# A change to a kernel

A Trainium2 kernel in Tile for eight cores. Each change is traced through the code before it is run; then its result is given, and at the end why.

## The inputs

From the reference program:

~~~python
D_MODEL = 1024
BATCH = 1
SEQ = 256
DEPTH = 2
D_CONV = D_MODEL
CONV_GROUPS = 8
SHORT_CONV_K = 3
D_RNN = D_MODEL
RNN_HEADS = 4
RNN_HEAD_DIM = D_RNN // RNN_HEADS
RNN_CONV_K = 4
LRU_C = 8.0
N_BRANCH = 2
D_FF = 2816
D_IN = 3 * D_CONV + 2 * D_RNN + N_BRANCH * D_MODEL
SPLITS = (D_CONV, 2 * D_CONV, 3 * D_CONV, 3 * D_CONV + D_RNN, 3 * D_CONV + 2 * D_RNN)
ALPHA = (2.0 * DEPTH) ** 0.25
BETA = (8.0 * DEPTH) ** -0.25
LN_EPS = 1e-5
kernel_name = "hybrid_shortconv_rglru_macaron_deepnorm"
_drawn_inputs = setup_float32
def setup_float32(seed: int = 0) -> dict:
    key = jax.random.key(0)
    ks = jax.random.split(key, 20)
    f32 = jnp.float32
    nrm = lambda k, shape, scale: jax.random.normal(k, shape, f32) * scale
    x = jax.random.normal(ks[0], (BATCH, SEQ, D_MODEL), f32)
    w_in = nrm(ks[1], (DEPTH, D_MODEL, D_IN), D_MODEL ** -0.5)
    b_merge = nrm(ks[2], (DEPTH, N_BRANCH * D_MODEL), 0.1)
    sc_w = nrm(ks[3], (DEPTH, SHORT_CONV_K, D_CONV), SHORT_CONV_K ** -0.5)
    rc_w = nrm(ks[4], (DEPTH, RNN_CONV_K, D_RNN), RNN_CONV_K ** -0.5)
    rc_b = nrm(ks[5], (DEPTH, D_RNN), 0.02)
    rg_w = nrm(ks[6], (DEPTH, 2, RNN_HEADS, RNN_HEAD_DIM, RNN_HEAD_DIM), RNN_HEAD_DIM ** -0.5)
    rg_b = nrm(ks[7], (DEPTH, 2, D_RNN), 0.1)
    u = jax.random.uniform(ks[8], (DEPTH, D_RNN), f32, 0.9, 0.999)
    s_a = u ** (1.0 / LRU_C)
    a_param = jnp.log(s_a) - jnp.log1p(-s_a)
    w_out_conv = nrm(ks[9], (DEPTH, D_CONV, D_MODEL), D_CONV ** -0.5)
    w_out_rnn = nrm(ks[10], (DEPTH, D_RNN, D_MODEL), D_RNN ** -0.5)
    w_o = nrm(ks[11], (DEPTH, D_MODEL, D_MODEL), BETA * D_MODEL ** -0.5)
    ffn_w1 = nrm(ks[12], (DEPTH, 2, D_MODEL, 2 * D_FF), D_MODEL ** -0.5)
    ffn_w2 = nrm(ks[13], (DEPTH, 2, D_FF, D_MODEL), BETA * D_FF ** -0.5)
    ln_g = 1.0 + nrm(ks[14], (DEPTH, 3, D_MODEL), 0.02)
    ln_b = nrm(ks[15], (DEPTH, 3, D_MODEL), 0.02)
    return {"x": x, "w_in": w_in, "b_merge": b_merge, "sc_w": sc_w, "rc_w": rc_w,
            "rc_b": rc_b, "rg_w": rg_w, "rg_b": rg_b, "a_param": a_param,
            "w_out_conv": w_out_conv, "w_out_rnn": w_out_rnn, "w_o": w_o,
            "ffn_w1": ffn_w1, "ffn_w2": ffn_w2, "ln_g": ln_g, "ln_b": ln_b}
def setup_float32(seed=0):
    import zlib
    import numpy as np
    out = dict(_drawn_inputs(seed))
    spreads = {}
    factors = {'b_merge': 5.035, 'rc_b': 3.927, 'rg_b': 8.0}
    for name, (base, spread) in spreads.items():
        noise = np.random.default_rng([zlib.crc32(name.encode()), seed]).standard_normal(out[name].shape)
        drawn = base * np.exp(spread * noise) if base else spread * noise
        out[name] = __import__('jax').numpy.asarray(drawn.astype(out[name].dtype))
    for name, factor in factors.items():
        out[name] = (out[name] * factor).astype(out[name].dtype)
    return out
def setup_inputs():
    return {k: jnp.asarray(v).astype(jnp.bfloat16) for k, v in setup_float32(0).items()}
~~~

## The kernel

This version passes the check below.

~~~python
from concourse import mybir, bass
from concourse.masks import make_identity
BF = mybir.dt.bfloat16
F32 = mybir.dt.float32
I32 = mybir.dt.int32
ALU = mybir.AluOpType
AF = mybir.ActivationFunctionType
ALL = ("core_a", "core_b", "hbm")
PAIR = ("core_a", "core_b")
G8 = [list(range(8))]
D = 1024
DFF = 2816
FS = DFF // 8
ALPHA = 4.0 ** 0.25
EPS = 1e-5
ALPHA_HI = 1.4140625
MAGIC = float(0x5F3759DF)
C0, C1, C2 = 1.87661283, -1.25212918, 0.37551654
MM = 62
LV = 127
LEAD = 1700
class Mark:
    def __init__(self, eng, fl):
        self.eng, self.fl = eng, fl
    def __getattr__(self, name):
        f = getattr(self.eng, name)
        def call(*a, **k):
            i = f(*a, **k)
            if self.fl.on:
                self.fl.marks.append((self.fl.end, i))
            return i
        return call
class Flow:
    def __init__(self):
        self.free = {}
        self.procs = []
        self.ev = {}
        self.n = 0
        self.cur = None
        self.fill = None
        self.on = False
        self.end = 0.0
        self.marks = []
        self.resv = {}
    def spawn(self, gen, vt=0.0, prio=0, h=None):
        self.n += 1
        p = [vt, prio, self.n, gen, None, h if h is not None else (self.cur[5] if self.cur else 0)]
        self.procs.append(p)
        c = self.cur
        self._advance(p)
        self.cur = c
    def _advance(self, p):
        self.cur = p
        try:
            p[4] = next(p[3])
        except StopIteration:
            self.procs.remove(p)
    def fire(self, name, delay=0.0):
        self.ev[name] = self.cur[0] + delay
    def run(self):
        while self.procs:
            best = None
            for p in self.procs:
                r = p[4]
                if r[0] == "wait":
                    if r[1] not in self.ev:
                        continue
                    start = max(p[0], self.ev[r[1]])
                else:
                    start = max(p[0], self.free.get(r[0], 0.0))
                    if r[0] == "DMA" and len(r) > 3:
                        for t in sorted(self.resv.values()):
                            if start + r[1] > t and start < t + 700:
                                start = t + 730
                key = (start, p[1], p[0], p[2])
                if best is None or key < best[0]:
                    best = (key, start, p)
            assert best is not None, [p[4] for p in self.procs]
            _, start, p = best
            r = p[4]
            if r[0] == "wait":
                p[0] = start
            else:
                eng, dur = r[0], r[1]
                self.start = start
                if eng == "PE" and self.fill:
                    self.fill(self.free.get("PE", 0.0), start, dur)
                self.free[eng] = self.end = start + dur
                p[0] = start + (r[2] if len(r) > 2 else dur + 200)
            self._advance(p)
def input_shard_spec():
    return {
        "sc_w": (None, None, ALL),
        "rc_w": (None, None, PAIR),
        "rc_b": (None, PAIR),
        "rg_w": (None, None, PAIR, None, "hbm"),
        "rg_b": (None, None, ALL),
        "a_param": (None, ALL),
        "w_out_conv": (None, None, ALL),
        "w_out_rnn": (None, None, ALL),
        "w_o": (None, ALL, None),
        "ffn_w2": (None, None, ALL, None),
    }
def kernel(tc, ins, outs):
    nc = tc.nc
    out = outs[0]
    pid = nc.sync.partition_id()
    vpid = nc.vector.partition_id()
    gpid = nc.gpsimd.partition_id()
    fl = Flow()
    V, S, P, T = Mark(nc.vector, fl), Mark(nc.scalar, fl), nc.gpsimd, Mark(nc.tensor, fl)
    Sync = mybir.DependencyInfo(mybir.DependencyClass.Sync, mybir.DependencyReason.DATA)
    E = mybir.EngineType
    with tc.sbuf_pool(name="w", bufs=1) as wp, tc.sbuf_pool(name="act", bufs=2) as ap, tc.psum_pool(
        name="ps", bufs=7
    ) as pp, tc.psum_pool(name="warm", bufs=1) as warmp, tc.manual_schedule(engines={E.PE, E.Activation, E.DVE, E.Pool, E.SP}):
        def bank(shape, dt=F32):
            return pp.tile(shape, dt, name="ps", tag="ps")
        wz = wp.tile([128, 512], BF, name="wz")
        V.memset(wz[:], 0.0)
        wps = warmp.tile([128, 512], F32, name="wps")
        cols = []
        def keep_warm(free, start, dur):
            t = free
            while t + 260 < start - 500:
                if sum(n for at, n in cols if at > t - 3400) < 3600:
                    nc.tensor.matmul(wps[:], wz[:, 0:128], wz[:], start=True, stop=True)
                    cols.append((t, 512))
                t += 260
            cols.append((start + dur / 2, dur / MM * 128))
        mm = T.matmul
        xtok = [ap.tile([128, D], BF, name=f"xtok{h}", tag="asrc", bufs=3) for h in (0, 1)]
        xin = ins["x"][0].rearrange("(h p) f -> p h f", p=128)
        nc.sync.dma_start(out=xtok[0][:], in_=xin[:, 0])
        apar = wp.tile([2, 128], BF, name="apar")
        nc.scalar.dma_start(out=apar[:], in_=ins["a_param"][:, :])
        nc.scalar.dma_start(out=xtok[1][:], in_=xin[:, 1])
        ident = wp.tile([128, 128], BF, name="ident")
        make_identity(nc, ident[:])
        ones = wp.tile([128, 128], BF, name="ones")
        V.memset(ones[:], 1.0 / D)
        al = wp.tile([128, 2, 128], BF, name="al")
        ahi = ALPHA_HI
        V.tensor_scalar(al[:, 0], ident[:], ahi, None, ALU.mult)
        V.tensor_scalar(al[:, 1], ident[:], ALPHA - ahi, None, ALU.mult)
        prm1 = wp.tile([96, 128], BF, name="prm1")
        prm2 = wp.tile([36, 128], BF, name="prm2")
        P.memset(prm2[:], 0.0)
        nc.gpsimd.dma_start(out=prm1[0:48], in_=ins["ln_g"].rearrange("l i (t p) -> (l i t) p", p=128))
        nc.gpsimd.dma_start(out=prm1[48:96], in_=ins["ln_b"].rearrange("l i (t p) -> (l i t) p", p=128))
        nc.gpsimd.dma_start(out=prm2[0:16], in_=ins["rc_w"].rearrange("l i (t p) -> (l i t) p", p=128))
        nc.gpsimd.dma_start(out=prm2[16:20], in_=ins["rc_b"].rearrange("l (t p) -> (l t) p", p=128))
        nc.gpsimd.dma_start(out=prm2[20:26], in_=ins["sc_w"].rearrange("l i p -> (l i) p"))
        nc.gpsimd.dma_start(out=prm2[28:32], in_=ins["rg_b"].rearrange("l g p -> (l g) p"))
        nc.gpsimd.dma_start(
            out=prm2[32:36],
            in_=ins["b_merge"].rearrange("l (g c) -> (l g) c", g=2)[:, bass.ds(gpid * 128, 128)],
        )
        W1, W2, WIN, RG, WOC, WOR, WO = {}, {}, {}, {}, {}, {}, {}
        for l in (0, 1):
            for s in (0, 1):
                W1[l, s] = wp.tile([128, 2, 8, FS], BF, name=f"w1_{l}{s}")
                W2[l, s] = wp.tile([128, 3, D], BF, name=f"w2_{l}{s}")
                V.memset(W2[l, s][0:32, 2, :], 0.0)
        def load(dur, name, dst, src):
            yield "DMA", dur, dur, 1
            i = nc.sync.dma_start(out=dst, in_=src)
            best = None
            for m in reversed(fl.marks):
                if fl.start > 9000 and m[0] <= fl.start - LEAD and (best is None or m[0] > best[0]):
                    best = m
            if best is not None:
                tc.add_manual_dep(i.ins, best[1].ins.name, Sync, reason="pace")
            if name is not None:
                fl.fire(name, 2000)
        def load_ffn(l, s):
            src = ins["ffn_w1"][l, s].rearrange("(k p) c -> p k c", p=128)
            for gu in (0, 1):
                for k in (0, 4):
                    yield from load(
                        1100,
                        ("w1", l, s, gu) if k else None,
                        W1[l, s][:, gu, k : k + 4, :],
                        src[:, k : k + 4, bass.ds(pid * FS + gu * DFF, FS)],
                    )
            src2 = ins["ffn_w2"][l, s]
            yield from load(
                1590, None, W2[l, s][:, 0:2, :], src2[0:256].rearrange("(k p) c -> p k c", p=128)
            )
            yield from load(600, ("w2", l, s), W2[l, s][32:128, 2, :], src2[256:352])
        def load_mix(l):
            src = ins["w_in"][l].rearrange("(k p) c -> p k c", p=128)
            seg = {}
            WIN[l] = seg
            xr = wp.tile([128, 8, 256], BF, name=f"wxr{l}")
            seg["xe"], seg["xo"] = xr[:, :, 0:128], xr[:, :, 128:256]
            for k in (0, 4):
                yield from load(
                    800,
                    ("xe", l) if k else None,
                    xr[:, k : k + 4, :],
                    src[:, k : k + 4, bass.ds((pid // 2) * 256 + 3 * D, 256)],
                )
            fl.fire(("xo", l), 2000)
            RG[l] = wp.tile([128, 2, 2, 128], BF, name=f"rg{l}")
            for g in (0, 1):
                yield from load(
                    370, ("rg", l) if g else None, RG[l][:, g], ins["rg_w"][l, g, 0].rearrange("(k p) c -> p k c", p=128)
                )
            for n, o in (("c", D), ("v", 2 * D), ("b", 0), ("y", 4 * D), ("ga", 5 * D), ("gb", 6 * D)):
                t = wp.tile([128, 8, 128], BF, name=f"w{n}{l}")
                seg[n] = t[:]
                for k in (0, 4):
                    yield from load(
                        730,
                        (n, l) if k else None,
                        t[:, k : k + 4, :],
                        src[:, k : k + 4, bass.ds(pid * 128 + o, 128)],
                    )
            WOC[l] = wp.tile([128, 8, 128], BF, name=f"woc{l}")
            yield from load(1460, ("woc", l), WOC[l][:], ins["w_out_conv"][l].rearrange("(k p) c -> p k c", p=128))
            WOR[l] = wp.tile([128, 8, 128], BF, name=f"wor{l}")
            yield from load(1460, ("wor", l), WOR[l][:], ins["w_out_rnn"][l].rearrange("(k p) c -> p k c", p=128))
            WO[l] = wp.tile([128, D], BF, name=f"wo{l}")
            yield from load(760, ("wo", l), WO[l][:], ins["w_o"][l])
        def loader():
            yield from load_ffn(0, 0)
            yield from load_mix(0)
            yield from load_ffn(0, 1)
            yield from load_ffn(1, 0)
            yield from load_mix(1)
            yield from load_ffn(1, 1)
        A2A, AGX, UA, UB = {}, {}, {}, {}
        for h in (0, 1):
            UA[h] = wp.tile([128, 8, 128], BF, name=f"ua{h}")
            UB[h] = wp.tile([128, 8, 128], BF, name=f"ub{h}")
            for s in (0, 1, 2):
                A2A[s, h] = wp.tile([128, 8, 128], BF, name=f"a2a{s}{h}")
                AGX[s, h] = wp.tile([128, 8, 128], BF, name=f"agx{s}{h}")
        shared = [t[:] for d in (A2A, AGX, UA, UB) for t in d.values()]
        sp = wp.tile([128, 2], F32, name="sp")
        tw = wp.tile([128, 1], F32, name="tw")
        for _ in range(5):
            T.matmul(wps[:], wz[:, 0:128], wz[:], start=True, stop=True)
        pap = bank([128, 2], BF)
        T.transpose(pap[:], apar[:], ident[0:2, 0:2])
        S.activation(sp[:], pap[:], AF.Softplus, scale=-1.0)
        S.activation(tw[:], sp[:, 0:1], AF.Tanh)
        cp4 = wp.tile([128, 2], F32, name="cp4")
        cm4 = wp.tile([128, 2], F32, name="cm4")
        cm8 = wp.tile([128, 2], F32, name="cm8")
        P.tensor_scalar(cp4[:], sp[:], 4.0, None, ALU.mult)
        P.tensor_scalar(cm4[:], sp[:], -4.0, None, ALU.mult)
        P.tensor_scalar(cm8[:], sp[:], -8.0, None, ALU.mult)
        X, XHL = {}, {}
        lnp = wp.tile([128, 2, 2, 3, 8], F32, name="lnp")
        chp = wp.tile([128, 36], F32, name="chp")
        hb = wp.tile([128, 8], F32, name="hb")
        DSC = {l: wp.tile([128, 3, 128], BF, name=f"dsc{l}") for l in (0, 1)}
        DRC = {l: wp.tile([128, 2, 4, 128], BF, name=f"drc{l}") for l in (0, 1)}
        CV = {l: wp.tile([128, 2 + 256], BF, name=f"cv{l}") for l in (0, 1)}
        XB = {l: wp.tile([128, 2, 3 + 256], BF, name=f"xb{l}") for l in (0, 1)}
        for l in (0, 1):
            V.memset(CV[l][:, 0:2], 0.0)
            V.memset(XB[l][:, :, 0:3], 0.0)
        def start(h):
            yield "PE", 500, 800
            pt = bank([128, 8, 128], BF)
            for f in range(8):
                T.transpose(pt[:, f, :], xtok[h][:, f * 128 : (f + 1) * 128], ident[:])
            xg = wp.tile([128, 8, 8, 16], BF, name=f"x0_{h}")
            e = "V" if h == 0 else "ACT"
            yield e, 1100
            (V.tensor_copy if h == 0 else S.copy)(
                xg[:].rearrange("p r f j -> p f r j"), pt[:].rearrange("p f (r j) -> p f r j", j=16)
            )
            X[h] = xg[:].rearrange("p r f j -> p r (f j)")
            fl.spawn(start_res(h), fl.cur[0])
            yield from half(h)
        def start_res(h):
            yield "V", 200
            xa = ap.tile([128, 128], BF, name="xb", tag="xb", bufs=4)
            V.tensor_copy(xa[:], X[h][:, bass.ds(vpid, 1), :].rearrange("p a f -> p (a f)"))
            XHL[h] = (xa[:], None)
        def params():
            yield "PE", 250, 500
            pt = bank([128, 128], BF)
            T.transpose(pt[:, 0:36], prm2[:], ident[0:36, 0:36])
            pt1 = bank([128, 128], BF)
            T.transpose(pt1[:, 0:96], prm1[:], ident[0:96, 0:96])
            yield "V", 350
            V.tensor_copy(chp[:], pt[:, 0:36])
            V.tensor_copy(lnp[:].rearrange("p a l i t -> p (a l i t)"), pt1[:, 0:96])
            V.tensor_scalar(hb[:], chp[:, 28:36], 0.5, None, ALU.mult)
            fl.spawn(diags(), fl.cur[0])
        def diags():
            for l in (0, 1):
                if l:
                    yield "wait", ("ua", 0, 0)
                for t in (0, 1):
                    yield "POOL", 1300
                    w = chp[:, l * 8 + t : l * 8 + t + 7 : 2].unsqueeze(2).to_broadcast([128, 4, 128])
                    P.tensor_tensor(DRC[l][:, t], ident[:].unsqueeze(1).to_broadcast([128, 4, 128]), w, ALU.mult)
                if l == 0:
                    fl.fire("par")
                yield "POOL", 1000
                w = chp[:, 20 + l * 3 : 23 + l * 3].unsqueeze(2).to_broadcast([128, 3, 128])
                P.tensor_tensor(DSC[l][:], ident[:].unsqueeze(1).to_broadcast([128, 3, 128]), w, ALU.mult)
        cm = tc.collective(replica_groups=G8, shared_outs=shared, sems=32)
        cc = cm.__enter__()
        sem_i = [0]
        def xchg(dst, src, made, **kw):
            yield "POOL", 100, 450
            fl.resv[id(dst)] = fl.cur[0]
            s = cc.sems[sem_i[0]]
            sem_i[0] += 1
            cc.remote_dma_broadcast_einops(dst[:], src, remote_sem=s, **kw)
            cc.wait_inc(s, 16, acquire=[dst[:]])
            yield "DMA", 730, 1130
            fl.resv.pop(id(dst))
        def a2a(dst, src, made):
            return xchg(dst, src, made, rearrange="R p S f -> S p R f")
        def gather(dst, src, made):
            return xchg(dst, src, made, repeat="R p f -> S p R f")
        def expect(dst, delay):
            fl.resv[id(dst)] = fl.cur[0] + delay
        def rsqrt(v, y, t, p, dur):
            yield "V", dur, dur + LV
            V.tensor_scalar(y.bitcast(I32), v.bitcast(I32), -0.5, MAGIC, ALU.mult, ALU.add)
            yield "V", dur, dur + LV
            V.tensor_tensor(t, y, y, ALU.mult)
            yield "V", dur, dur + LV
            V.tensor_tensor(t, t, v, ALU.mult)
            yield "V", dur, dur + LV
            V.tensor_scalar(p, t, C2, C1, ALU.mult, ALU.add)
            yield "V", dur, dur + LV
            V.tensor_tensor(t, p, t, ALU.mult)
        def evac(dst, src, scale, eng):
            if eng == "ACT":
                return S.activation(dst, src, AF.Copy, scale=scale)
            return V.tensor_scalar(dst, src, scale, None, ALU.mult)
        def reduce_ln(l, s, h, po, scale):
            expect(A2A[s, h], 1300)
            src = ap.tile([128, 8, 8, 16], BF, name="asrc", tag="asrc", bufs=3)
            o = src[:].rearrange("p r f j -> p f r j")
            yield "ACT", 480, 0
            evac(o[:, 0:4], po[0][:].rearrange("p f (r j) -> p f r j", j=16), scale, "ACT")
            yield "V", 600
            made = evac(o[:, 4:8], po[1][:].rearrange("p f (r j) -> p f r j", j=16), scale, "V")
            rv = A2A[s, h]
            yield from a2a(rv, src[:].rearrange("p r f j -> p r (f j)"), made)
            yield "PE", 11 * MM, 11 * MM + 250
            sm = bank([128, 128])
            xh, xl = XHL[h]
            mm(sm[:], al[:, 0], xh, start=True, stop=False)
            mm(sm[:], al[:, 1], xh, start=False, stop=False)
            if xl is not None:
                mm(sm[:], al[:, 0], xl, start=False, stop=False)
            for r in range(8):
                i = mm(sm[:], ident[:], rv[:, r, :], start=False, stop=(r == 7))
            zz = ap.tile([128, 2, 128], BF, name="zz")
            yield "ACT", 160, 0
            S.activation(zz[:, 1], sm[:], AF.Square)
            yield "ACT", 160, 360
            S.copy(zz[:, 0], sm[:])
            yield "PE", 8 * 25, 0
            st = bank([128, 2, 16])
            for f in range(8):
                i = mm(st[:], ones[:], zz[:, :, f * 16 : f * 16 + 16], start=(f == 0), stop=(f == 7))
            expect(AGX[s, h], 2900)
            yield "V", 200, 450
            z = ap.tile([128, 8, 16], F32, name="z")
            V.tensor_copy(z[:].rearrange("p f j -> p (f j)"), sm[:])
            mu2 = ap.tile([128, 16], F32, name="mu2")
            yield "ACT", 64, 210
            S.activation(mu2[:], st[:, 0], AF.Square)
            v = ap.tile([128, 16], F32, name="v")
            yield "V", 85, 0
            V.scalar_tensor_tensor(v[:], st[:, 1], EPS, mu2[:], ALU.add, ALU.subtract)
            mu = ap.tile([128, 16], F32, name="mu")
            yield "V", 80, 210
            V.tensor_copy(mu[:], st[:, 0])
            g = lnp[:, 0, l, s, :].unsqueeze(2).to_broadcast([128, 8, 16])
            b = lnp[:, 1, l, s, :].unsqueeze(2).to_broadcast([128, 8, 16])
            zc = ap.tile([128, 8, 16], F32, name="zc")
            zg = ap.tile([128, 8, 16], F32, name="zg")
            yield "POOL", 870, 0
            P.tensor_tensor(zc[:], z[:], mu[:].unsqueeze(1).to_broadcast([128, 8, 16]), ALU.subtract)
            P.tensor_tensor(zg[:], zc[:], g, ALU.mult)
            zg_at = fl.free["POOL"] + 200
            y = ap.tile([128, 16], F32, name="y")
            t = ap.tile([128, 16], F32, name="t")
            pq = ap.tile([128, 16], F32, name="pq")
            yield from rsqrt(v[:], y[:], t[:], pq[:], 85)
            yield "V", 85, 85 + LV
            V.scalar_tensor_tensor(y[:], t[:], C0, y[:], ALU.add, ALU.mult)
            fl.cur[0] = max(fl.cur[0], zg_at)
            zn = ap.tile([128, 8, 16], F32, name="zn")
            yield "V", 200, 200 + LV
            V.tensor_tensor(zn[:], zg[:], y[:].unsqueeze(1).to_broadcast([128, 8, 16]), ALU.mult)
            xb = ap.tile([128, 8, 16], BF, name="xb", bufs=4)
            yield "V", 200
            made = V.tensor_tensor(xb[:], zn[:], b, ALU.add)
            fl.spawn(next_res(h, zn, b, xb), fl.cur[0] + 200, 2)
            yield from gather(AGX[s, h], xb[:].rearrange("p f j -> p (f j)"), made)
            X[h] = AGX[s, h]
        def next_res(h, zn, b, xb):
            yield "POOL", 400, 400
            xr = ap.tile([128, 8, 16], F32, name="xr")
            P.tensor_tensor(xr[:], zn[:], b, ALU.add)
            yield "POOL", 400, 400
            xl = ap.tile([128, 8, 16], BF, name="xl", bufs=4)
            P.tensor_tensor(xl[:], xr[:], xb[:], ALU.subtract)
            XHL[h] = (xb[:].rearrange("p f j -> p (f j)"), xl[:].rearrange("p f j -> p (f j)"))
        def mm8(dst, w, x, last=True):
            for k in range(8):
                i = mm(dst, w(k), x[:, :, k * 16 : k * 16 + 16], start=(k == 0), stop=(k == 7))
        def ffn(l, s, h, ls):
            x = X[h]
            w1, w2 = W1[l, s], W2[l, s]
            key = ("ffn", l, s, h)
            pg = bank([128, 3, 128])
            yield "wait", ("w1", l, s, 0)
            for m, o in enumerate((0, 128, 224)):
                yield "PE", 8 * MM, 8 * MM
                mm8(pg[:, m, :], lambda k: w1[:, 0, k, o : o + 128], x)
            sg = ap.tile([128, 3, 128], F32, name="sg")
            hh = ap.tile([128, 3, 128], BF, name="hh")
            def silu():
                th = sg
                yield "ACT", 371
                S.activation(th[:], pg[:], AF.Tanh, scale=0.5)
                yield "V", 469
                V.scalar_tensor_tensor(sg[:], th[:], 1.0, pg[:], ALU.add, ALU.mult)
                fl.fire(key + ("sg",))
            fl.spawn(silu(), fl.cur[0] + 250)
            pu = bank([128, 3, 128])
            yield "wait", ("w1", l, s, 1)
            for m, o in enumerate((0, 128, 224)):
                yield "PE", 8 * MM, 8 * MM
                mm8(pu[:, m, :], lambda k: w1[:, 1, k, o : o + 128], x)
                def gate(m=m):
                    yield "wait", key + ("sg",)
                    yield "V", 200
                    V.tensor_tensor(hh[:, m], sg[:, m], pu[:, m, :], ALU.mult)
                    fl.fire(key + (m,))
                if m == 2:
                    fl.spawn(gate_all(key, hh, sg, pu), fl.cur[0] + 250)
            po = [bank([128, 4, 128]), bank([128, 4, 128])]
            yield "wait", ("w2", l, s)
            expect(A2A[ls, h], 3100)
            for k in range(3):
                yield "wait", key + (k,)
                yield "PE", 8 * MM, 8 * MM
                for f in range(8):
                    i = mm(
                        po[f // 4][:, f % 4, :],
                        w2[:, k, f * 128 : f * 128 + 128],
                        hh[:, k, :],
                        start=(k == 0 and f % 4 == 0),
                        stop=(k == 2 and f % 4 == 3),
                    )
            fl.cur[0] += 200
            yield from reduce_ln(l, ls, h, po, 0.25)
        def gate_all(key, hh, sg, pu):
            yield "wait", key + ("sg",)
            for m in range(3):
                yield "V", 200
                V.tensor_tensor(hh[:, m], sg[:, m], pu[:, m, :], ALU.mult)
                fl.fire(key + (m,))
        HLAST = {}
        def rnn(l, h):
            x = X[h]
            xb = XB[l]
            t0 = h * 128
            px = bank([128, 2, 128])
            yield "wait", ("xe", l)
            for i, n in enumerate(("xe", "xo")):
                yield "PE", 8 * MM, 8 * MM
                mm8(px[:, i, :], lambda k: WIN[l][n][:, k, :], x)
            fl.cur[0] += 250
            fl.fire(("inproj", l, h))
            yield "ACT", 260
            S.copy(xb[:, :, 3 + t0 : 131 + t0], px[:])
            yield "wait", "par"
            pc = [bank([128, 128]), bank([128, 128])]
            yield "PE", 8 * MM, 8 * MM + 250
            for t in (0, 1):
                for i in range(4):
                    k = mm(pc[t][:], DRC[l][:, t, i, :], xb[:, t, t0 + i : t0 + i + 128], start=(i == 0), stop=(i == 3))
            xc = ap.tile([128, 2, 128], BF, name="xc")
            yield "ACT", 160, 0
            S.activation(xc[:, 0, :], pc[0][:], AF.Identity, bias=chp[:, 16 + l * 2 : 17 + l * 2])
            yield "V", 200
            V.tensor_scalar(xc[:, 1, :], pc[1][:], chp[:, 17 + l * 2 : 18 + l * 2], None, ALU.add)
            yield "wait", ("rg", l)
            pr = bank([128, 128])
            pi = bank([128, 128])
            yield "PE", 4 * MM, 4 * MM + 250
            for k in (0, 1):
                mm(pr[:], RG[l][:, 1, k, :], xc[:, k, :], start=(k == 0), stop=(k == 1))
            for k in (0, 1):
                i = mm(pi[:], RG[l][:, 0, k, :], xc[:, k, :], start=(k == 0), stop=(k == 1))
            thr = ap.tile([128, 128], F32, name="thr")
            yield "ACT", 160
            S.activation(thr[:], pr[:], AF.Tanh, scale=0.5, bias=hb[:, l * 2 + 1 : l * 2 + 2])
            tl = ap.tile([128, 128], F32, name="tl")
            yield "ACT", 200, 200
            S.activation(tl[:], thr[:], AF.Tanh, scale=cp4[:, l : l + 1], bias=cp4[:, l : l + 1])
            e2 = ap.tile([128, 128], F32, name="e2")
            yield "ACT", 200, 200
            S.activation(e2[:], thr[:], AF.Exp, scale=cm8[:, l : l + 1], bias=cm8[:, l : l + 1])
            thi = ap.tile([128, 128], F32, name="thi")
            yield "ACT", 160, 160
            S.activation(thi[:], pi[:], AF.Tanh, scale=0.5, bias=hb[:, l * 2 : l * 2 + 1])
            a = ap.tile([128, 128], F32, name="a")
            yield "ACT", 200, 0
            S.activation(a[:], thr[:], AF.Exp, scale=cm4[:, l : l + 1], bias=cm4[:, l : l + 1])
            expect(UB[h], 3000)
            m2 = ap.tile([128, 128], F32, name="m2")
            yield "V", 200, 200 + LV
            V.scalar_tensor_tensor(m2[:], e2[:], 1.0, tl[:], ALU.add, ALU.mult)
            if h == 0:
                V.memset(m2[:, 0:1], 1.0)
            vq = ap.tile([128, 128], F32, name="vq")
            y = ap.tile([128, 128], F32, name="ym")
            own = xc[:, bass.ds(vpid % 2, 1), :].rearrange("p a f -> p (a f)")
            def gated():
                yield "V", 200, 200 + LV
                V.scalar_tensor_tensor(vq[:], thi[:], 1.0, own, ALU.add, ALU.mult)
                yield "V", 200, 200 + LV
                V.scalar_tensor_tensor(vq[:], vq[:], 0.5, m2[:], ALU.mult, ALU.mult)
                yield "V", 200, 200 + LV
                V.tensor_tensor(vq[:], vq[:], y[:], ALU.mult)
                fl.fire(("q", l, h))
            t = ap.tile([128, 128], F32, name="tm")
            pq = ap.tile([128, 128], F32, name="pm")
            r = rsqrt(m2[:], y[:], t[:], pq[:], 200)
            yield next(r)
            yield next(r)
            fl.spawn(gated(), fl.cur[0])
            yield from r
            bb = ap.tile([128, 128], F32, name="bb")
            yield "wait", ("q", l, h)
            yield "V", 200, 200 + LV
            V.scalar_tensor_tensor(bb[:], t[:], C0, vq[:], ALU.add, ALU.mult)
            hs = ap.tile([128, 128], F32, name="hs")
            if h:
                yield "wait", ("hs", l)
            yield "V", 320
            V.tensor_tensor_scan(hs[:], a[:], bb[:], 0.0 if h == 0 else HLAST[l][:, 127:128], ALU.mult, ALU.add)
            HLAST[l] = hs
            if h == 0:
                fl.fire(("hs", l))
            ub = ap.tile([128, 128], BF, name="ubs")
            yield "wait", ("gl", l, h)
            yield "V", 200
            made = V.scalar_tensor_tensor(ub[:], hs[:], 0.5, GL[h][:], ALU.mult, ALU.mult)
            yield from gather(UB[h], ub[:], made)
            fl.fire(("ub", l, h))
        GL, TG = {}, {}
        def conv(l, h):
            x = X[h]
            cv = CV[l]
            t0 = h * 128
            yield "wait", ("inproj", l, h)
            fl.cur[0] -= 250
            pcv = bank([128, 4, 128])
            for i, n in enumerate(("c", "v", "b", "y")):
                yield "wait", (n, l)
                yield "PE", 8 * MM, 8 * MM
                mm8(pcv[:, i, :], lambda k: WIN[l][n][:, k, :], x)
            fl.spawn(conv2(l, h, pcv), fl.cur[0] + 250, 1)
            pga = bank([128, 2, 128])
            for i, n in enumerate(("ga", "gb")):
                yield "wait", (n, l)
                yield "PE", 8 * MM, 8 * MM
                mm8(pga[:, i, :], lambda k: WIN[l][n][:, k, :], x)
            fl.cur[0] += 250
            tgab = ap.tile([128, 2, 128], F32, name="tgab")
            for i in (0, 1):
                yield "ACT", 160, 160
                S.activation(tgab[:, i, :], pga[:, i, :], AF.Tanh, scale=0.5, bias=hb[:, 4 + l * 2 + i : 5 + l * 2 + i])
            TG[h] = tgab
            fl.fire(("tg", l, h))
        def conv2(l, h, pcv):
            cv = CV[l]
            t0 = h * 128
            csb = ap.tile([128, 3, 128], F32, name="csb")
            yield "ACT", 160
            S.copy(csb[:, 0], pcv[:, 0, :])
            yield "V", 200
            V.tensor_tensor(cv[:, 2 + t0 : 130 + t0], csb[:, 0], pcv[:, 1, :], ALU.mult)
            yield "ACT", 260, 0
            S.copy(csb[:, 1:3], pcv[:, 2:4, :])
            pc = bank([128, 128])
            expect(UA[h], 1100)
            yield "PE", 3 * MM, 3 * MM + 250
            for i in range(3):
                k = mm(pc[:], DSC[l][:, i, :], cv[:, t0 + i : t0 + i + 128], start=(i == 0), stop=(i == 2))
            ua = ap.tile([128, 128], BF, name="uas")
            yield "V", 200
            made = V.tensor_tensor(ua[:], csb[:, 1], pc[:], ALU.mult)
            fl.spawn(send_ua(l, h, ua, made), fl.cur[0], 0)
            yb = csb[:, 2]
            y2 = ap.tile([128, 128], F32, name="y2")
            yield "ACT", 200
            S.activation(y2[:], yb, AF.Square)
            yield "V", 200
            V.scalar_tensor_tensor(y2[:], y2[:], 1.0 / 0.044715, yb, ALU.add, ALU.mult)
            tg = ap.tile([128, 128], F32, name="tg")
            yield "ACT", 200
            S.activation(tg[:], y2[:], AF.Tanh, scale=0.7978845608028654 * 0.044715)
            gl = ap.tile([128, 128], F32, name="gl")
            yield "V", 200
            V.scalar_tensor_tensor(gl[:], tg[:], 1.0, yb, ALU.add, ALU.mult)
            GL[h] = gl
            fl.fire(("gl", l, h))
        def send_ua(l, h, ua, made):
            yield from gather(UA[h], ua[:], made)
            fl.fire(("ua", l, h))
        def mixer(l, h):
            fl.spawn(conv(l, h), fl.cur[0], 1)
            me = fl.cur
            yield from rnn(l, h)
            py = bank([128, 2, 128])
            mmt = ap.tile([128, 2, 128], F32, name="mm")
            for i, (w, u, n, wn) in enumerate(((WOC[l], UA[h], "ua", "woc"), (WOR[l], UB[h], "ub", "wor"))):
                yield "wait", (n, l, h)
                yield "wait", (wn, l)
                yield "PE", 8 * MM, 8 * MM
                for r in range(8):
                    k = mm(py[:, i, :], w[:, r, :], u[:, r, :], start=(r == 0), stop=(r == 7))
            yield "wait", ("tg", l, h)
            fl.cur[0] += 250
            yield "V", 330
            V.scalar_tensor_tensor(mmt[:], TG[h][:], 1.0, py[:], ALU.add, ALU.mult)
            m = ap.tile([128, 128], BF, name="m")
            expect(A2A[1, h], 2000)
            yield "V", 200
            V.tensor_tensor(m[:], mmt[:, 0], mmt[:, 1], ALU.add)
            yield "wait", ("wo", l)
            po = [bank([128, 4, 128]), bank([128, 4, 128])]
            yield "PE", 8 * MM, 8 * MM + 200
            for f in range(8):
                k = mm(po[f // 4][:, f % 4, :], WO[l][:, f * 128 : f * 128 + 128], m[:], start=True, stop=True)
            yield from reduce_ln(l, 1, h, po, 0.5)
        def half(h):
            for l in (0, 1):
                yield from ffn(l, 0, h, 0)
                yield from mixer(l, h)
                yield from ffn(l, 1, h, 2)
            ot = ap.tile([128, 2, 512], BF, name="ot", tag="asrc", bufs=3)
            for k, e in ((0, "ACT"), (1, "V")):
                pt = bank([128, 4, 128], BF)
                xf = ap.tile([128, 4, 128], BF, name=f"xf{k}", tag="sg", bufs=2)
                yield "V", 330, 200
                V.tensor_copy(
                    xf[:].rearrange("p f (r j) -> p f r j", j=16),
                    X[h][:].rearrange("p r (f j) -> p f r j", j=16)[:, k * 4 : k * 4 + 4],
                )
                yield "PE", 4 * MM, 4 * MM
                for f in range(4):
                    T.transpose(pt[:, f, :], xf[:, f, :], ident[:])
                yield e, 600, 0
                pf = pt[:].rearrange("p f t -> p (f t)")
                (S.copy if e == "ACT" else V.tensor_copy)(ot[:, k], pf)
                (nc.sync if h == 0 or k else nc.scalar).dma_start(
                    out=out[0, h * 128 : h * 128 + 128, k * 512 : k * 512 + 512], in_=ot[:, k]
                )
        fl.fill = keep_warm
        fl.on = True
        fl.spawn(loader(), 3000.0, prio=1)
        fl.spawn(params(), 10500.0)
        for h in (0, 1):
            fl.spawn(start(h), 4700.0, h=h)
        fl.run()
        cm.__exit__(None, None, None)
~~~

## The check

Each version is built for the chip and then run in the instruction-level simulator with its race detector on. The run must end, and the outputs must be finite and agree with the reference within bounds. A version can fail by a data race, a semaphore race, a deadlock, NaN or inf, wrong values, a read of memory that it has not written, or a refusal by the build. The simulator fills memory that was never written with NaN and refuses most reads of bytes that still belong to an earlier tile. Tile gives a tile its slot at its first write; tiles of one tag take their slots in the order in which the code first writes them, while other ready work may be reordered; a deadlock over slots is found when the kernel is built.

## Change 1, to the kernel above

~~~diff
--- before.py
+++ after.py
@@ -72,7 +72,7 @@
                         for t in sorted(self.resv.values()):
                             if start + r[1] > t and start < t + 700:
                                 start = t + 730
-                key = (start, p[1], p[0], p[2])
+                key = (start, p[1], p[5], p[0], p[2])
                 if best is None or key < best[0]:
                     best = (key, start, p)
             assert best is not None, [p[4] for p in self.procs]
@@ -83,10 +83,12 @@
             else:
                 eng, dur = r[0], r[1]
                 self.start = start
+                late = 0
                 if eng == "PE" and self.fill:
-                    self.fill(self.free.get("PE", 0.0), start, dur)
+                    late = self.fill(self.free.get("PE", 0.0), start, dur)
+                    dur += late
                 self.free[eng] = self.end = start + dur
-                p[0] = start + (r[2] if len(r) > 2 else dur + 200)
+                p[0] = start + (r[2] + late if len(r) > 2 else dur + 200)
             self._advance(p)
 def input_shard_spec():
     return {
@@ -128,6 +130,8 @@
                     cols.append((t, 512))
                 t += 260
             cols.append((start + dur / 2, dur / MM * 128))
+            cold = sum(n for at, n in cols if start - 5100 < at < start - 1700) < 2900
+            return dur * 0.65 if cold else 0
         mm = T.matmul
         xtok = [ap.tile([128, D], BF, name=f"xtok{h}", tag="asrc", bufs=3) for h in (0, 1)]
         xin = ins["x"][0].rearrange("(h p) f -> p h f", p=128)
@@ -482,6 +486,10 @@
             fl.fire(("inproj", l, h))
             yield "ACT", 260
             S.copy(xb[:, :, 3 + t0 : 131 + t0], px[:])
+            if h == 0:
+                fl.fire(("xb", l))
+            else:
+                yield "wait", ("xb", l)
             yield "wait", "par"
             pc = [bank([128, 128]), bank([128, 128])]
             yield "PE", 8 * MM, 8 * MM + 250
@@ -591,6 +599,10 @@
             S.copy(csb[:, 0], pcv[:, 0, :])
             yield "V", 200
             V.tensor_tensor(cv[:, 2 + t0 : 130 + t0], csb[:, 0], pcv[:, 1, :], ALU.mult)
+            if h == 0:
+                fl.fire(("cv", l))
+            else:
+                yield "wait", ("cv", l)
             yield "ACT", 260, 0
             S.copy(csb[:, 1:3], pcv[:, 2:4, :])
             pc = bank([128, 128])
~~~

### Trace

1. Hunks in order.
- Sort key in `Flow.run`: `p[5]` (the half) goes in after priority. It alters which process is emitted first on a tie, so possibly every engine queue and the first-write order of tags such as `ps` (7 banks).
- `late` in `run`: stretches modelled PE durations.
- `keep_warm`: returns `dur * 0.65` or 0. These lines themselves issue no instruction.
- `rnn`: fires or waits on `("xb", l)`; concerns `XB[l]`, [128, 2, 259].
- `conv2`: fires or waits on `("cv", l)`; concerns `CV[l]`, [128, 258].
No semaphore, shape, pool or operand is altered.

2. Is `p[5]` defined for every process? `spawn` builds `[vt, prio, self.n, gen, None, h ...]`, six entries. For `loader` and `params`, `self.cur` is None, so h = 0. `start` gets h=0 and h=1. Children such as `conv`, `silu` and `next_res` take `self.cur[5]`, and `_advance` sets `self.cur = p` before the generator runs. All entries are integers, and `p[2]` is unique, so the tuple comparison never reaches a generator.

3. Does `late` always get a number? `self.fill` is `keep_warm`, installed before the first spawn, and `keep_warm` has no early return. `return dur * 0.65 if cold else 0` yields a number on both branches. `start + (r[2] + late if len(r) > 2 else dur + 200)` adds `late` once on each branch, since `dur` already holds it. `cols.append` uses the unstretched `dur`. First trip: at start near 5200, no column lies in the window, so cold is true and 500 becomes 825. A middle trip with dense columns returns 0. The last trips touch only transposes.

4. Does the reordering break the exchange through `XB`? Half 0 writes columns 3..130 and half 1 writes 131..258. Half 1's conv reads from `t0 + i` = 128, so it needs columns 128..130 from half 0. If half 1 were emitted first, its matmuls would read bytes never written. Now `yield "wait", ("xb", l)` holds half 1 until `fl.fire(("xb", l))`, which follows half 0's `S.copy`. Columns 0..2 come from the memset at setup. The copy-to-matmul dependence is then seen in emission order and gets its semaphore from Tile.

5. Same question for `CV`: half 1's taps start at column 128 and need 128..129, written by half 0 in columns 2..129. The fire follows `V.tensor_tensor(cv[...])`, and the wait precedes the conv matmuls. Closed by `yield "wait", ("cv", l)`.

6. Can either wait starve the emitter, tripping `assert best is not None`? Half 0's waits before its fires are on weight loads and on its own events. Its `("w1", ...)`, `("xe", l)`, `(n, l)` and `("inproj", l, 0)` events come from the loader and from half 0 itself; none comes from half 1. Half 1 waits on half 0 in layer 0 and again in layer 1, always one way, as with the existing `("hs", l)`. No cycle in the emitter.

7. Other cross-process data without an event: `DSC[0]` is written after `fl.fire("par")`, and `conv2` waits on nothing for it. `params` starts at 10500, so the Pool work ends near 15000. `conv2` is spawned only after `("y", 0)`: loads from 3000 give 6590 for the FFN, 1600, 740 and 4 × 1460, near 17800, plus 2000. The producer is emitted well ahead. For layer 1, `diags` waits on `("ua", 0, 0)`, followed by two FFNs before use. `chp` and `lnp` are emitted near 11400; the first `reduce_ln` cannot begin before `("w2", 0, 0)` near 11600 plus matmuls, and reads `lnp` only after an exchange. Stretching PE moves consumers later. `params` has a PE step of its own, 250, at most about 160 longer.

8. Does `XHL[h]` stay current? `next_res` needs two Pool steps of 400 after the LN; the next reader is a whole FFN or mixer later. Priority 2 decides ties only. The first version is set by `start_res` on V, long before the first `reduce_ln`.

9. Semaphores: `cc.sems[sem_i[0]]` advances in emission order. Per half and layer there are three a2a, three gathers into `AGX`, one `UA` and one `UB`: 8, times 4 = 32, matching `sems=32`. Emission is host-side and uses no core id, so every core uses the same index for the same exchange. Reuse of `UA[h]` in layer 1 follows the chain of half h: its readers precede the a2a of step 1, whose arrival from every core precedes the later sends. The half order plays no part.

10. Can the new order exhaust the seven `ps` banks? This is the open danger: the emitter does not count banks. In the mixer a half holds `pcv` and `pga`, plus pairs `pc`, `pc` then `pr`, `pi`. In layer 0 the loads throttle both halves: `pcv` of both (2), `pr` and `pi` of half 0 (2), `px` or two `pc` of half 1 (1 to 2, perhaps 3 at a handover) come to 5 to 7. `pga` first comes with `ga`, about 1.5 µs after `y`, when `pr` and `pi` tend to be gone. In an FFN a half holds `pg`, `pu` and two `po`, and `pg` is finished by `silu` before the first `po` write.
Favouring half 0 on ties lets it run its bursts together and drain sooner, while half 1 opens fewer banks at once. The count is thus not pushed up in any traced window, though the complete order cannot be formed by hand.

11. Two-slot tags such as `hs`, `csb`, `tgab`: each half writes one per layer. In layer 0, `hs` of half 0 is held until half 1's scan, which uses the other slot; layer 1 comes after both. While half 1 waits on `("cv", l)` its `csb` is already open; half 0's takes the second slot, so the wait cannot shut half 0 out. PSUM `pcv` of half 1 is likewise open during that wait, one bank held longer only when half 1 leads, which the new key makes rarer.

12. Bank conflicts: each live tile has its own bank, and dependences are still derived by Tile from the emitted order. No operand changed, so legality and values are as before: only order moves.

13. Weighing: the halo reads are the riskiest accesses, and `yield "wait", ("xb", l)` with its `cv` twin closes them. The remaining doubt is a deadlock over the seven banks from an emission order not fully computable here; no traced window exceeds seven. The forecast is a pass, with deadlock as the leading alternative.

Verdict before the run: it passes the check (chance of passing: 74 in 100).

### Result

The version passed the check.

## Why change 1 passed

A near version read memory that it had not written, or went out of bounds:

~~~text
concourse.bass_interp.WorkerFailure: Worker process crashed during simulation: 1 (exit code 1), 3 (exit code 1), 4 (exit code 1), 5 (exit code 1), 6 (exit code 1), 7 (exit code 1), 8 (exit code 1)
Worker 1 raised RuntimeError: Attempt to read data for sbuf tensor xb0_197 (id: 53) accessed memory that's partially uninitialized
(The other workers' errors are in this exception's `raised`, and on stderr.)
~~~

From that version to this one:

~~~diff
--- before.py
+++ after.py
@@ -73,5 +73,5 @@
                             if start + r[1] > t and start < t + 700:
                                 start = t + 730
-                key = (start, p[1], -p[5], p[0], p[2])
+                key = (start, p[1], p[5], p[0], p[2])
                 if best is None or key < best[0]:
                     best = (key, start, p)
@@ -84,8 +84,10 @@
                 eng, dur = r[0], r[1]
                 self.start = start
+                late = 0
                 if eng == "PE" and self.fill:
-                    self.fill(self.free.get("PE", 0.0), start, dur)
+                    late = self.fill(self.free.get("PE", 0.0), start, dur)
+                    dur += late
                 self.free[eng] = self.end = start + dur
-                p[0] = start + (r[2] if len(r) > 2 else dur + 200)
+                p[0] = start + (r[2] + late if len(r) > 2 else dur + 200)
             self._advance(p)
 def input_shard_spec():
@@ -129,4 +131,6 @@
                 t += 260
             cols.append((start + dur / 2, dur / MM * 128))
+            cold = sum(n for at, n in cols if start - 5100 < at < start - 1700) < 2900
+            return dur * 0.65 if cold else 0
         mm = T.matmul
         xtok = [ap.tile([128, D], BF, name=f"xtok{h}", tag="asrc", bufs=3) for h in (0, 1)]
@@ -483,4 +487,8 @@
             yield "ACT", 260
             S.copy(xb[:, :, 3 + t0 : 131 + t0], px[:])
+            if h == 0:
+                fl.fire(("xb", l))
+            else:
+                yield "wait", ("xb", l)
             yield "wait", "par"
             pc = [bank([128, 128]), bank([128, 128])]
@@ -592,4 +600,8 @@
             yield "V", 200
             V.tensor_tensor(cv[:, 2 + t0 : 130 + t0], csb[:, 0], pcv[:, 1, :], ALU.mult)
+            if h == 0:
+                fl.fire(("cv", l))
+            else:
+                yield "wait", ("cv", l)
             yield "ACT", 260, 0
             S.copy(csb[:, 1:3], pcv[:, 2:4, :])
~~~

The place that broke is the halo in `XB[0]`. Half 0 writes columns 3 to 130 and half 1 writes 131 to 258. Half 1's first tap reads from `t0 + i` = 128, so columns 128 to 130 must come from half 0's `S.copy`. Tile derives dependences from the order in which the code emits instructions, so a read emitted before that copy has no writer to be ordered behind.

The near version had `-p[5]` in its key, which prefers half 1 on ties, and it had no wait. Its message, "sbuf tensor xb0_197", carries the name given by `name=f"xb{l}"` at l = 0, and "partially uninitialized" fits a read where columns 128 to 130 are still unwritten. The message names no instruction, but only the conv matmuls in `rnn` read `XB`. Half 0's matmuls read columns 0 to 130, which the memset and half 0's own earlier copy have written, so the reader is half 1's.

Here `yield "wait", ("xb", l)` holds half 1's emission until `fl.fire(("xb", l))`, which stands after half 0's copy. Positive `p[5]` also favours half 0, but only on ties. The wait, the sign of `p[5]` and the `late` stretch all differ from the near version and were not run apart; only the wait forces the copy to be emitted first. The `("cv", l)` pair guards columns 128 and 129 of `CV` in the same way; a failure there was not run.

The earlier passing kernel had the same reads, protected only by modelled times and spawn order, `p[0], p[2]`.

On a chip. No chip run of this version is shown, and a pass in the simulator leaves that open.

The trace in hindsight. The forecast was right. Step 4 decided it: it named the columns and the line, and the near run bears it out.

Step 3 is false: "At start near 5200, no column lies in the window, so cold is true and 500 becomes 825". The first PE step starts at 4700. `keep_warm` has by then put eight columns of 512 at 0 to 1820, 4096 in all, inside -400 to 3000. Since 4096 is not below 2900, 500 stays. At 5200 seven remain, 3584, again not cold.

Step 6's "on weight loads and on its own events" omits `"par"`, fired by `diags`, which half 0 meets before its layer 1 fires; the conclusion stands.

Step 10 leaves out `conv2`'s `pc`, the mixer's `py` and `po`, and `reduce_ln`'s `sm` and `st`; its count was an estimate. The pass settles that the build found no bank deadlock.

Step 2's "All entries are integers" holds for `p[5]` but not for the whole key: `start` and `p[0]` are floats, which compare just as well. Step 12's "only order moves" is too narrow: the modelled times also set how many filler matmuls `keep_warm` emits and which instruction a load's "pace" dependence names. Neither touches a value that is checked.

To carry over. When a host-side emission order is re-keyed, find each read of a buffer that another process writes, here among others the halo columns of `XB` and `CV`, and prefer an explicit wait on the writer's emission to modelled times or a tie-break.
